# A change to a kernel

A Trainium2 kernel in raw Bass. Each change is traced through the code before it is run; then its result is given, and at the end why.

## The inputs

From the reference program:

~~~python
D_MODEL = 1024
BATCH = 1
SEQ = 128
DEPTH = 2
DEC_BATCH = 1
DEC_SEQ = 256
PAST_LEN = 128
GRID_W = 64
A_WIDTH = D_MODEL // 4
B_WIDTH = D_MODEL // 4
C_WIDTH = D_MODEL // 2
MIX_WIDTH = A_WIDTH + B_WIDTH + C_WIDTH
N_HEADS_ATTN = 8
HEAD_DIM = C_WIDTH // N_HEADS_ATTN
POOL_WINDOWS = (2, 4, 8, 16)
N_POOL_GROUPS = 4
POOL_GROUP_C = B_WIDTH // N_POOL_GROUPS
NA_ROWS_MAX = 8
NA_COLS = 16
NA_QB = NA_COLS
NA_KB = 2 * NA_COLS
PEER_HEADS = 8
PEER_KEYS = 128
PEER_EXPERTS = PEER_KEYS * PEER_KEYS
PEER_TOPK = 16
PEER_QDIM = 256
PEER_HALF = PEER_QDIM // 2
PEER_CHUNK = 128
IN_COLS = 3 * A_WIDTH + B_WIDTH + 3 * C_WIDTH
IN_SPLITS = [A_WIDTH, 2 * A_WIDTH, 3 * A_WIDTH, 3 * A_WIDTH + B_WIDTH,
             3 * A_WIDTH + B_WIDTH + C_WIDTH, 3 * A_WIDTH + B_WIDTH + 2 * C_WIDTH]
N_MOD = 6
EPS = 1e-6
NEG_INF = -1e30
kernel_name = 'hybrid_conv_pool_natten_peer_diffusion_step'
_drawn_inputs = setup_inputs
def setup_inputs(seed: int = 0) -> dict:
    key = jax.random.key(seed)
    ks = jax.random.split(key, 21)
    nrm = jax.random.normal
    f32 = jnp.float32
    D = D_MODEL
    return {
        'x_prompt': nrm(ks[0], (BATCH, SEQ, D), f32),
        'x_sample': nrm(ks[1], (DEC_BATCH, DEC_SEQ, D), f32),
        'c': nrm(ks[2], (DEC_BATCH, D), f32),
        'cache_k': nrm(ks[3], (DEC_BATCH, DEPTH, N_HEADS_ATTN, PAST_LEN, HEAD_DIM), f32),
        'cache_v': nrm(ks[4], (DEC_BATCH, DEPTH, N_HEADS_ATTN, PAST_LEN, HEAD_DIM), f32),
        'c_ctx': nrm(ks[5], (D,), f32),
        'norm1_g': 1.0 + 0.1 * nrm(ks[6], (DEPTH, D), f32),
        'norm2_g': 1.0 + 0.1 * nrm(ks[7], (DEPTH, D), f32),
        'w_ada': nrm(ks[8], (DEPTH, D, N_MOD * D), f32) * (0.5 * D ** -0.5),
        'b_ada': 0.02 * nrm(ks[9], (DEPTH, N_MOD * D), f32),
        'w_in': nrm(ks[10], (DEPTH, D, IN_COLS), f32) * D ** -0.5,
        'conv_w': nrm(ks[11], (DEPTH, 3, A_WIDTH), f32) * 3 ** -0.5,
        'pool_w': nrm(ks[12], (DEPTH, N_POOL_GROUPS, POOL_GROUP_C, POOL_GROUP_C), f32) * POOL_GROUP_C ** -0.5,
        'pool_scale': 1.0 + 0.1 * nrm(ks[13], (DEPTH, B_WIDTH), f32),
        'rpb': 0.1 * nrm(ks[14], (DEPTH, N_HEADS_ATTN, 2 * NA_ROWS_MAX - 1, 2 * NA_COLS - 1), f32),
        'w_out': nrm(ks[15], (DEPTH, MIX_WIDTH, D), f32) * MIX_WIDTH ** -0.5,
        'peer_wq': nrm(ks[16], (DEPTH, D, PEER_HEADS * PEER_QDIM), f32) * D ** -0.5,
        'peer_subkeys': nrm(ks[17], (DEPTH, PEER_HEADS, 2, PEER_KEYS, PEER_HALF), f32) * PEER_HALF ** -0.5,
        'peer_u': nrm(ks[18], (DEPTH, PEER_EXPERTS, D), f32) * D ** -0.5,
        'peer_v': nrm(ks[19], (DEPTH, PEER_EXPERTS, D), f32) * 0.5,
        'final_g': 1.0 + 0.1 * nrm(ks[20], (D,), f32),
    }
def setup_inputs(seed=0):
    import zlib
    import numpy as np
    out = dict(_drawn_inputs(seed))
    spreads = {}
    factors = {'rpb': 7.575}
    for name, (base, spread) in spreads.items():
        noise = np.random.default_rng([zlib.crc32(name.encode()), seed]).standard_normal(out[name].shape)
        drawn = base * np.exp(spread * noise) if base else spread * noise
        out[name] = __import__('jax').numpy.asarray(drawn.astype(out[name].dtype))
    for name, factor in factors.items():
        out[name] = (out[name] * factor).astype(out[name].dtype)
    return out
~~~

## The kernel

This version passes the check below. Parts that the changes do not touch are left out, as marked.

~~~python
from contextlib import ExitStack
import numpy as np
import concourse.bass as bass
from concourse import mybir
F32 = mybir.dt.float32
F32R = mybir.dt.float32r
U32 = mybir.dt.uint32
BF16 = mybir.dt.bfloat16
ALU = mybir.AluOpType
ACT = mybir.ActivationFunctionType
AX = mybir.AxisListType
P = 128
D = 1024
KC = D // P
DEPTH = 2
TCTX, TLAT = 128, 256
T = TCTX + TLAT
TB = T // P
SEGS = ((0, TCTX), (TCTX, T))
EPS = 1e-6
WCOLS = 256
AW = D // 4
CW = D // 2
NH, HD = 8, 64
SCALE = HD ** -0.5
# ... lines 26 to 29 left out
PAD = 8
PW = T + 4 * PAD
SEG_AT = (PAD, TCTX + 3 * PAD)
# ... lines 33 to 35 left out
G = 4
NG = NB // G
NEG = -3.0e38
ROW_ADA, ROW_G1, ROW_G2, ROW_PS, ROW_CONV, ROW_FG, NROWS = 0, 48, 56, 64, 66, 72, 80
SH1, SC1, GT1, SH2, SC2, GT2 = (KC * i for i in range(6))
C_ID, C_ONE, C_IOTA, C_RCNT = 0, 128, 256, 384
NCONST = C_RCNT + 2 * T
# ... lines 43 to 51 stand in the diff
WR = 4
AR = 4
U_PER = NB // 2
V_PER = 2 * NG
SP_OUT0, SP_WQ0 = 2 * N_IN, 2 * (N_IN + N_OUT)
# ... lines 57 to 64 stand in the diff
PIECES = 8
GATE_PIECES = {0: (0, 1, 2), 1: (3, 4, 5), 2: (6, 7)}
TAIL_PIECES = {2: (3,), 3: (4,)}
ROUTE_STEPS = 16
BASE = 16512
class Signal:
    def __init__(self, nc, ctx, name, per, credit=0):
        self.sem = ctx.enter_context(nc.semaphore(name))
        self.per, self.credit = per, credit
    def at(self, l, k):
        return l * self.per + (self.credit + k)
class Chain:
    def __init__(self, eng, sig, base, per):
        self.eng, self.sem, self.base, self.per, self.n = eng, sig.sem, base, per, 0
    def then(self, ins, passed=None):
        self.n += 1
        ins.then_inc(self.sem, 1)
        self.eng.wait_ge(self.sem, self.base + self.n)
        if passed is not None:
            self.eng.sem_inc(passed.sem, 1)
    def close(self):
        assert self.n == self.per, (self.n, self.per)
def build(nc, x_t, c_t, c_rows, vecs_t, w_ada, w_mod, w_in, w_out, w_q, subkeys_t, u_t, v_t, bias_t, pool_t, ck_t, cv_t, consts,
          y_t, k_t, v_n):
    ctx = ExitStack()
    place = [BASE]
    def at(name, shape, dtype=F32, offset=None):
        size = (2 if dtype == BF16 else 4) * int(np.prod(shape[1:]))
        if offset is None:
            offset = place[0]
            place[0] += -(-size // 32) * 32
        assert offset + size <= nc.sbuf_usable_end, (name, offset + size)
        return nc.alloc_sbuf_tensor_at(name, list(shape), dtype, offset=offset)
# ... lines 98 to 102 left out
    vecs = at("vecs", [P, NROWS])
# ... lines 104 to 111 left out
    h_hi = at("h_hi", [P, KC, T], F32R)
    h_lo = at("h_lo", [P, KC, T], F32R)
    u_hi = at("u_hi", [P, 2, KC, P], F32R)
    u_lo = at("u_lo", [P, 2, KC, P], F32R)
    arena = place[0]
    branch = at("branch", [P, 6, T])
    pool_in = at("pool_in", [P, 2, PW])
    pool_s = at("pool_s", [P, 2, PW])
    pool_r = at("pool_r", [P, 2, PW])
    pool_d = at("pool_d", [P, 2, T])
    conv_u = at("conv_u", [P, 2, T])
    qT = at("qT", [P, 4, T])
    kT = at("kT", [P, 4, T])
    vN = at("vN", [P, TB, CW])
    y = at("y", [P, KC, T])
    cV = at("cV", [P, CW])
    cKT = at("cKT", [P, 4, P])
    bias = at("bias", [P, 2, NH, TLAT])
    norm_t = at("norm_t", [P, 3, T])
    pool_blk = at("pool_blk", [P, 2, P])
    mod_raw = at("mod_raw", [P, 8 * P])
    pr = at("pr", [P, 3, KEYS])
    prT = at("prT", [P, 2, 3, P])
    rcnt = at("rcnt", [P, 2, T])
    place[0] = arena
    act_h = at("act_h", [P, AR, T])
    hidden_end = place[0]
    s_sb = at("s_sb", [P, HP, NK])
    s_all = at("s_all", [P, TB - 1, HP, NK])
# ... lines 141 to 155 left out
    place[0] = hidden_end
# ... lines 157 to 167 left out
    ps = ctx.enter_context(nc.psum_tensor([P, 8, 512], F32))
# ... lines 169 to 171 left out
    ones = cst[:, C_ONE:C_ONE + P]
    iota = cst[:, C_IOTA:C_IOTA + P]
    def S(name, per, credit=0):
        return Signal(nc, ctx, name, per, credit)
# ... lines 176 to 181 left out
    vec_rdy = S("vec_rdy", 1)
    w_ld = [S(f"w_ld{i}", 16 * FILLS) for i in range(WR)]
    mix_ld = S("mix_ld", 16)
    w_used = S("w_used", W_PER[0])
    sq_rdy = S("sq_rdy", 2 * KC)
# ... lines 187 to 193 left out
    ada_evac = S("ada_evac", 2)
    ada_tr = S("ada_tr", 2)
    mods_rdy = S("mods_rdy", 2)
    mods_ch = S("mods_ch", 2)
    sh_rdy = S("sh_rdy", 3 * 4)
# ... lines 199 to 206 stand in the diff
    pad_rdy = S("pad_rdy", 1)
    poolw_ld = S("poolw_ld", 16)
# ... lines 209 to 216 stand in the diff
    nmax_rdy = S("nmax_rdy", NU)
    exp_rdy = S("exp_rdy", NU, credit=3)
    pr_rdy = S("pr_rdy", NU)
    t_mm = S("t_mm", NU)
    t_evac = S("t_evac", NU, credit=2)
    o_mm = S("o_mm", NU)
    o_evac = S("o_evac", NU, credit=1)
    xo_mm = S("xo_mm", KC)
    xo_evac = S("xo_evac", KC, credit=2)
# ... lines 226 to 251 left out
    NV = 2 * NB
# ... lines 253 to 271 left out
    block = ctx.enter_context(nc.Block())
    def seg_cols(v):
        return slice(SEGS[v][0], SEGS[v][1])
    def ada_tile(slot):
# ... lines 276 to 282 stand in the diff
    def split_source(l, M):
        return wring[:, split_tile(l, M) % WR, :, (M % 2) * P:(M % 2 + 1) * P]
    def mods_wait(eng, l, which):
        if l == 0:
            eng.wait_ge(mods_rdy.sem, which + 1)
# ... lines 288 to 308 left out
    def _(sp):
        for sig in g_st:
            sp.sem_inc(sig.sem, sig.credit)
        for sig in act_st:
            sp.sem_inc(sig.sem, sig.credit)
        sp.dma_start(cst[:], consts[:, 0:C_RCNT]).then_inc(const_ld.sem, 16)
        sp.dma_start(c_in[:], c_t).then_inc(c_ld.sem, 16)
        sp.dma_start(vec_all[:], vecs_t).then_inc(vec_ld.sem, 16)
# ... lines 317 to 328 stand in the diff
                if n < WR:
                    sp.wait_ge(vlo_rdy.sem, vlo_rdy.at(l, G * (n + 1 - WR)))
                else:
                    sp.wait_ge(w_used.sem, w_used.at(l, n + 1 - WR))
# ... lines 333 to 339 left out
            for n in range(WR):
                sp.wait_ge(w_used.sem, w_used.at(l, W_PER[l] + n + 1 - WR))
# ... lines 342 to 416 left out
        for pair in range(4):
# ... lines 418 to 422 left out
    def _(pool):
        nc.gpsimd.memset(silu_c[:], 0.0).then_inc(zero_rdy.sem, 1)
        def next_modulation():
# ... lines 426 to 451 left out
            pool.sem_inc(next_mods_rdy.sem, 1)
        for l in range(DEPTH):
            pool.wait_ge(xa_evac.sem, xa_evac.at(l, 0))
            pool.sem_inc(pool_passed.sem, 1)
            pool.dma_start(rcnt[:].rearrange("p b t -> p (b t)"), consts[:, C_RCNT:]).then_inc(mix_ld.sem, 16)
            nc.gpsimd.memset(pool_in[:], 0.0).then_inc(pad_rdy.sem, 1)
            pool.dma_start(pool_blk[:], pool_t[l]).then_inc(poolw_ld.sem, 16)
# ... lines 459 to 465 stand in the diff
            pool.wait_ge(kv_st.sem, kv_st.at(l, 32))
            pool.sem_inc(pool_passed.sem, 1)
            if l == 0:
                next_modulation()
    @block.tensor
    def _(pe):
        for sig in (gq_mm, h_mm, v_mm):
            pe.sem_inc(sig.sem, sig.credit)
        def sums(N, blocks):
            for k in blocks:
                pe.wait_ge(sq_rdy.sem, N * KC + (k + 1))
                last = nc.tensor.matmul(ps[:, 5, 0:T], ones, h[:, k], start=(k == 0), stop=(k == KC - 1))
                if k == KC - 1:
                    last.then_inc(sum_mm.sem, 1)
        pe.wait_ge(const_ld.sem, 16)
        for l in range(DEPTH):
            pe.wait_ge(silu_rdy.sem, 1)
# ... lines 483 to 486 left out
            def modulation(n, t, banks):
                tile_in(n)
                w = ada_tile(n % WR)
                cols, half = divmod(t, 2)
                out = slice((cols % 4) * P, (cols % 4 + 1) * P)
                for k in range(KC // 2):
                    for j in range(4):
                        last = nc.tensor.matmul(ps[32 * j:32 * j + 32, banks[cols // 4], out],
                                                silu_c[:, half * (KC // 2) + k], w[:, k, j * P:(j + 1) * P],
                                                start=(half == 0 and k == 0),
                                                stop=(half == 1 and k == KC // 2 - 1))
                last.then_inc(w_used.sem, 1)
            def modulation_turned(part_, banks):
                pe.wait_ge(ada_evac.sem, ada_evac.at(l, part_ + 1))
                for i, bank in enumerate(banks):
                    for k in range(4):
                        at_ = (4 * i + k) * P
                        last = nc.tensor.transpose(ps[:, bank, k * P:(k + 1) * P], mod_raw[:, at_:at_ + P], ident)
                last.then_inc(ada_tr.sem, 1)
            if l == 0:
                for n in range(N_ADA1):
                    modulation(n, n, (6,))
# ... lines 509 to 535 stand in the diff
                    for k in range(KC):
# ... lines 537 to 554 stand in the diff
                q = qT[rows, head // 2, q_cols]
                pe.wait_ge(exp_rdy.sem, exp_rdy.at(l, n - 2))
                bank = s_bank(n)
                if b == 0:
                    nc.tensor.matmul(ps[:, bank, 0:P], q, kT[rows, head // 2, 0:TCTX], start=True, stop=True) \
# ... lines 560 to 566 left out
            scores(0)
            scores(1)
# ... lines 569 to 578 stand in the diff
                    pe.wait_ge(t_evac.sem, t_evac.at(l, n - 1))
                    for k in range(blocks):
                        last = nc.tensor.transpose(ps[:, 2 + n % 2, k * P:(k + 1) * P],
                                                   pr[:, n % 3, k * P:(k + 1) * P], ident)
                    last.then_inc(t_mm.sem, 1)
                if n >= 1:
                    m = n - 1
                    head, b, blocks, _ = unit(m)
                    pair = slice((head // 2) * P, (head // 2 + 1) * P)
                    values = [vN[:, 0, pair]] if b == 0 else [vN[:, 1, pair], vN[:, 2, pair], cV[:, pair]]
                    pe.wait_ge(t_evac.sem, t_evac.at(l, m + 1))
                    pe.wait_ge(o_evac.sem, o_evac.at(l, m))
# ... lines 591 to 594 left out
            pe.wait_ge(o_evac.sem, o_evac.at(l, NU))
            column_blocks(SP_OUT0, KC, xo_mm, xo_evac, 1,
                          after=lambda m: sums(2 * l + 1, [m - 2] if m >= 2 else []))
# ... lines 598 to 600 left out
            def route_scores(tb):
                for n in range(4):
# ... lines 603 to 610 left out
                    if tb == TB - 1 and n % 2:
                        pe.wait_ge(sc_mm.sem, sc_mm.at(l, 4 * tb + n + 1))
                        pe.sem_inc(w_used.sem, 1)
# ... lines 614 to 646 left out
            def unit_step(i, n, last_units):
# ... lines 648 to 650 left out
                pe.wait_ge(vlo_rdy.sem, M + (1 + vlo_rdy.credit))
# ... lines 652 to 655 left out
                for tb in range(TB):
                    cols = slice(tb * P, (tb + 1) * P)
# ... lines 658 to 664 left out
            pe.sem_inc(pe_passed.sem, 1)
# ... lines 666 to 675 left out
        sums(2 * DEPTH, range(KC))
    @block.scalar
    def _(act):
        for sig in (pj_evac, exp_rdy, t_evac, o_evac, pq_evac, s_next, gq_evac, gelu_rdy):
            act.sem_inc(sig.sem, sig.credit)
        def squares(x_in, l, rise, blocks=range(KC)):
            for k in blocks:
                act.wait_ge(x_in.sem, x_in.at(l, rise + k + 1))
                nc.scalar.activation(h[:, k], x[:, k], ACT.Square).then_inc(sq_rdy.sem, 1)
        def root(N):
            act.wait_ge(var_rdy.sem, N + 1)
            nc.scalar.activation(norm_t[:, 1], norm_t[:, 0], ACT.Sqrt).then_inc(std_rdy.sem, 1)
        def high(l, i, src, pair):
            blocks = slice(2 * pair, 2 * pair + 2)
            nc.scalar.copy(h_hi[:, blocks], src[:, blocks]).then_inc(sh_rdy.sem, 1)
        def columns_high(l, M):
            n = split_tile(l, M)
            act.wait_ge(w_ld[n % WR].sem, w_ld[n % WR].at(l, 16 * (n // WR + 1)))
            nc.scalar.copy(u_hi[:, M % 2], split_source(l, M)).then_inc(ch_rdy.sem, 1)
        def norm(N, l, which):
            if which is not None:
                mods_wait(act, l, which)
            for pair in range(4):
                k = 2 * pair
                act.wait_ge(xn_rdy.sem, N * 4 + (pair + 1))
                if which is None:
                    last = nc.scalar.activation(h[:, k], h[:, k], ACT.Copy, scale=vecs[:, ROW_FG + k:ROW_FG + k + 1])
                else:
                    shift = (SH1, SH2)[which]
                    for v in range(2):
                        last = nc.scalar.activation(h[:, k, seg_cols(v)], h[:, k, seg_cols(v)], ACT.Identity,
                                                    scale=gs[l][:, which, k, v:v + 1],
                                                    bias=mods[l][:, shift + k, v:v + 1])
                last.then_inc(h_rdy.sem, 1)
                if which is not None:
                    act.wait_ge(h_rdy.sem, N * 4 + (pair + 1))
                    act.wait_ge(hv_rdy.sem, N * 4 + (pair + 1))
# ... lines 713 to 717 left out
        for l in range(DEPTH):
# ... lines 719 to 721 left out
            nc.scalar.copy(vecs[:], vec_all[:, l]).then_inc(vec_rdy.sem, 1)
            root(2 * l)
            if l == 0:
                act.wait_ge(w_used.sem, w_used.at(l, N_ADA1))
                nc.scalar.copy(mod_raw[:, 0:4 * P], ps[:, 6]).then_inc(ada_evac.sem, 1)
# ... lines 727 to 775 stand in the diff
                    act.wait_ge(t_mm.sem, t_mm.at(l, m + 1))
                    if m >= 2:
                        act.wait_ge(o_mm.sem, o_mm.at(l, m - 1))
                    nc.scalar.copy(prT[:, m % 2].rearrange("p k q -> p (k q)")[:, 0:cols],
                                   ps[:, 2 + m % 2, 0:cols]).then_inc(t_evac.sem, 1)
                if n >= 2:
                    m = n - 2
                    head, _, _, q_cols = unit(m)
                    rows = slice((head % 2) * HD, (head % 2 + 1) * HD)
# ... lines 785 to 793 stand in the diff
                squares(xo_evac, l, 0, (m,))
            root(2 * l + 1)
            norm(2 * l + 1, l, 1)
            act.wait_ge(kv_st.sem, kv_st.at(l, 32))
            for m in range(HP):
                act.wait_ge(pq_mm.sem, pq_mm.at(l, m + 1))
                nc.scalar.copy(pq[:, m], ps[:, m % 2, 0:T]).then_inc(pq_evac.sem, 1)
                if m < HP - 2:
                    columns_high(l, SP_WQ0 + 2 + m)
            for tb in range(TB):
                to = s_sb if tb == 0 else s_all[:, tb - 1]
# ... lines 805 to 808 left out
            def hidden_step(jb, s, split=True, gelu=True):
                J = l * NB + (jb * 8 + s)
                if gelu:
                    p = (s - 1) % AR
                    act.wait_ge(h_mm.sem, J + h_mm.credit)
# ... lines 814 to 816 left out
                if split:
# ... lines 818 to 820 left out
                    act.wait_ge(h_mm.sem, J + h_mm.credit)
# ... lines 822 to 825 left out
            def last_gelu(jb):
                act.wait_ge(h_mm.sem, l * NB + (jb * 8 + h_mm.credit))
                act.wait_ge(act_st[AR - 1].sem, act_st[AR - 1].at(l, 0) + (jb * (8 // AR) - 1) * 16)
                nc.scalar.activation(act_h[:, AR - 1], ps[:, 7, 0:T], ACT.Gelu_apprx_tanh).then_inc(gelu_rdy.sem, 1)
# ... lines 830 to 886 left out
    def _(dve):
        for sig in (xo_evac, vlo_rdy, xa_evac):
            dve.sem_inc(sig.sem, sig.credit)
        V = nc.vector
        def norm(N, which, before=None):
# ... lines 892 to 932 left out
        for l in range(DEPTH):
            def modulation(which, banks, scale, gain):
                dve.wait_ge(ada_tr.sem, ada_tr.at(l, which + 1))
                dve.wait_ge(vec_rdy.sem, vec_rdy.at(l, 1))
                ch = Chain(dve, mods_ch, mods_ch.at(l, which), 1)
                for i, bank in enumerate(banks):
                    rows = slice(16 * (which + i), 16 * (which + i + 1))
                    last = V.tensor_tensor(mods[0][:, rows], ps[:, bank].rearrange("p (j v) -> p j v", v=32)[:, :, 0:2],
                                           vecs[:, rows].unsqueeze(2).to_broadcast([P, 16, 2]), ALU.add)
                ch.then(last)
                ch.close()
                V.scalar_tensor_tensor(gs[0][:, which], mods[0][:, scale:scale + KC], 1.0,
                                       vecs[:, gain:gain + KC].unsqueeze(2).to_broadcast([P, KC, 2]),
# ... lines 946 to 952 stand in the diff
                dve.wait_ge(ch_rdy.sem, ch_rdy.at(l, M + 1))
                V.tensor_tensor(u_lo[:, M % 2], split_source(l, M), u_hi[:, M % 2].bitcast(F32), ALU.subtract) \
                    .then_inc(cl_rdy.sem, 1)
            def ahead():
                if l == 0:
                    modulation(0, (6,), SC1, ROW_G1)
                columns_low(0)
                columns_low(1)
# ... lines 961 to 1018 stand in the diff
                    head, b, _, _ = unit(n)
                    keys = P if b == 0 else KEYS
                    dve.wait_ge(s_mm.sem, s_mm.at(l, n + 1))
# ... lines 1022 to 1037 stand in the diff
                    dve.wait_ge(exp_rdy.sem, exp_rdy.at(l, m + 1))
# ... lines 1039 to 1045 stand in the diff
                add_gated(l, GT1, k % 2, k, xo_evac)
                columns_low(SP_OUT0 + 2 + k)
            norm(2 * l + 1, 1)
            for pair in range(4):
# ... lines 1050 to 1061 left out
            with dve.Fori(0, TB) as tb:
# ... lines 1063 to 1066 left out
                dve.sem_inc(dve_passed.sem, 1)
# ... lines 1068 to 1268 left out
def column_tiles(w, n):
    return w.reshape(DEPTH, KC, P, -1, n).transpose(0, 3, 2, 1, 4).reshape(DEPTH, -1, P, KC * n)
def laid_out(x_prompt, x_sample, c, cache_k, cache_v, c_ctx, norm1_g, norm2_g, w_ada, b_ada, w_in, conv_w, pool_w,
             pool_scale, rpb, w_out, peer_wq, peer_subkeys, peer_u, peer_v, final_g):
    x_t = np.concatenate([x_prompt[0], x_sample[0]]).T.reshape(KC, P, T).transpose(1, 0, 2)
    c_t = np.stack([c_ctx, c[0]]).reshape(2, KC, P).transpose(2, 0, 1)
    rows = [np.concatenate([b_ada[l], norm1_g[l], norm2_g[l], pool_scale[l], conv_w[l].reshape(-1), final_g])
            for l in range(DEPTH)]
    vecs_t = np.stack(rows).reshape(DEPTH, NROWS, P).transpose(2, 0, 1)
    ada = w_ada[0].reshape(2, KC // 2, P, 12, 512).transpose(3, 0, 2, 1, 4).reshape(24, P, -1)
    mod = w_ada[1].reshape(D, N_MOD, 2, P).transpose(1, 3, 2, 0).reshape(N_MOD, P, -1)
    c_rows = np.stack([c_ctx, c[0]]).reshape(1, 2 * D)
# ... lines 1281 to 1284 left out
    for g in range(4):
        half = slice((g % 2) * 64, (g % 2) * 64 + 64)
# ... lines 1287 to 1293 stand in the diff
OUTS = [("y_t", (P, KC, T)), ("k_t", (DEPTH, P, 4, TCTX)), ("v_n", (DEPTH, TCTX, CW))]
def kernel(**inputs):
# ... lines 1296 to 1315 left out
~~~

## The check

Each version is built for the chip and then run in the instruction-level simulator with its race detector on. The run must end, and the outputs must be finite and agree with the reference within bounds. A version can fail by a data race, a semaphore race, a deadlock, NaN or inf, wrong values, a read of memory that it has not written, or a refusal by the build. The simulator fills memory that was never written with NaN and refuses most reads of bytes that still belong to an earlier tile.

## Change 1, to the kernel above

~~~diff
--- before.py
+++ after.py
@@ -43,9 +43,17 @@
 N_ADA1, N_ADA2, N_IN, N_OUT, N_WQ = 8, 16, 10, 4, 8
 N_MOD = 24
 MOD_UNIT = 32
-W_IN0 = (N_ADA1, 0)
-W_ADA2 = (W_IN0[0] + N_IN, None)
-W_OUT0 = (W_ADA2[0] + N_ADA2, N_IN)
+IN_TILES = (4, 5, 6, 7, 8, 9, 3, 0, 1, 2)
+FILL = (6, 7, 0, 1, 4, 5, 2, 3)
+N_QK, N_V = 8, 2 * TB
+N_FIRST = N_QK + N_V
+SP_FILL = N_QK + 4
+ADA_BEHIND = (3, 3, 3, 3, 2, 2, 0, 0, 0, 0)
+W_IN = (tuple(N_ADA1 + i + sum(ADA_BEHIND[:i]) for i in range(N_IN)), tuple(range(N_IN)))
+W_ADA2 = tuple(W_IN[0][i] + 1 + a for i in range(N_IN) for a in range(ADA_BEHIND[i]))
+ADA_AFTER = {1: (0, 1, 2), 3: (3, 4, 5), 5: (6, 7, 8), 7: (9, 10, 11), 8: (12,), 9: (13,), 11: (14,), 12: (15,)}
+PAIRS = ((0, 1, 2, 3), (2, 1, 0, 3), (0, 1, 2, 3))
+W_OUT0 = (N_ADA1 + N_IN + N_ADA2, N_IN)
 W_WQ0 = tuple(n + N_OUT for n in W_OUT0)
 W_SK0 = tuple(n + N_WQ for n in W_WQ0)
 W_PER = tuple(n + 2 for n in W_SK0)
@@ -57,8 +65,6 @@
 N_SPLIT = SP_WQ0 + 2 * N_WQ
 assert all(n % WR == 0 for n in W_PER) and U_PER % WR == 0 and V_PER % WR == 0
 FILLS = (W_PER[0] + U_PER + V_PER) // WR
-ADA_TURN = 18
-OUT_AHEAD = 21
 TOPK_STEPS, GATE_STEPS = 24, 16
 TB_TURNS = (TOPK_STEPS + GATE_STEPS) // 8
 EXP_STEP = 16
@@ -199,8 +205,8 @@
     sl_rdy = S("sl_rdy", 3 * 4)
     ch_rdy = S("ch_rdy", N_SPLIT)
     cl_rdy = S("cl_rdy", N_SPLIT)
-    pj_mm = S("pj_mm", 22)
-    pj_evac = S("pj_evac", 22, credit=2)
+    pj_mm = S("pj_mm", N_FIRST + KC)
+    pj_evac = S("pj_evac", N_FIRST + KC, credit=2)
     kv_st = S("kv_st", 32)
     cache_ld = S("cache_ld", 32)
     bias_ld = S("bias_ld", 16)
@@ -209,8 +215,9 @@
     conv_ch = S("conv_ch", 4)
     pool_ch = S("pool_ch", 6)
     pd_rdy = S("pd_rdy", 1)
-    pool_mm = S("pool_mm", 1)
-    branch_rdy = S("branch_rdy", 1)
+    pool_mm = S("pool_mm", 2)
+    pool_evac = S("pool_evac", 2)
+    branch_rdy = S("branch_rdy", 2)
     NU = 3 * NH
     s_mm = S("s_mm", NU)
     att_ch = S("att_ch", 2 * NU)
@@ -276,7 +283,7 @@
         return wring[:, slot].rearrange("p k n -> p (k n)").rearrange("p (k n) -> p k n", k=KC // 2)
     def split_tile(l, M):
         if M < SP_OUT0:
-            return W_IN0[l] + M // 2
+            return W_IN[l][M // 2]
         if M < SP_WQ0:
             return W_OUT0[l] + (M - SP_OUT0) // 2
         return W_WQ0[l] + (M - SP_WQ0) // 2
@@ -317,12 +324,16 @@
         sp.dma_start(x[:], x_t).then_inc(x_ld.sem, 16)
         for l in range(DEPTH):
             for n in range(W_PER[l]):
-                for first, count, ada in ((0, N_ADA1, 0), (W_ADA2[0], N_ADA2, N_ADA1)):
-                    if l == 0 and first <= n < first + count:
-                        tile = w_ada[n - first + ada]
-                for first, count, src in ((W_IN0[l], N_IN, w_in), (W_OUT0[l], N_OUT, w_out), (W_WQ0[l], N_WQ, w_q)):
-                    if first <= n < first + count:
-                        tile = src[l, n - first]
+                if l == 0 and n < N_ADA1:
+                    tile = w_ada[n]
+                elif l == 0 and n in W_ADA2:
+                    tile = w_ada[N_ADA1 + W_ADA2.index(n)]
+                elif n in W_IN[l]:
+                    tile = w_in[l, W_IN[l].index(n)]
+                elif n < W_WQ0[l]:
+                    tile = w_out[l, n - W_OUT0[l]]
+                elif n < W_SK0[l]:
+                    tile = w_q[l, n - W_WQ0[l]]
                 dst = wring[:, n % WR].rearrange("p k n -> p (k n)")
                 if n >= W_SK0[l]:
                     tile, dst = subkeys_t[l, n - W_SK0[l]], dst[:, 0:8 * P]
@@ -459,7 +470,7 @@
             pool.dma_start(bias[:].rearrange("p a h k -> p (a h k)"), bias_t[l]).then_inc(bias_ld.sem, 16)
             pool.dma_start(cKT[:].rearrange("p k m -> p (k m)"), ck_t[l]).then_inc(cache_ld.sem, 16)
             pool.dma_start(cV[:], cv_t[l]).then_inc(cache_ld.sem, 16)
-            pool.wait_ge(pj_evac.sem, pj_evac.at(l, 22))
+            pool.wait_ge(pj_evac.sem, pj_evac.at(l, N_FIRST))
             pool.sem_inc(pool_passed.sem, 1)
             pool.dma_start(v_n[l], vN[:, 0]).then_inc(kv_st.sem, 16)
             pool.dma_start(k_t[l], kT[:, :, 0:TCTX]).then_inc(kv_st.sem, 16)
@@ -509,27 +520,33 @@
                 modulation_turned(0, (6,))
             def columns_split(M):
                 pe.wait_ge(cl_rdy.sem, cl_rdy.at(l, M + 1))
-                if M % 2:
+                if M % 2 and not (l == 0 and M < SP_FILL):
                     pe.sem_inc(w_used.sem, 1)
             def column_blocks(first, count, mm, evac, moving, after=None):
+                order = [2 * pair + b for pair in PAIRS[moving] for b in range(2)]
                 for m in range(count):
                     columns_split(first + m)
                     pe.wait_ge(evac.sem, evac.at(l, m - 1))
-                    for k in range(KC):
-                        if m == 0 and k % 2 == 0:
-                            pe.wait_ge(sl_rdy.sem, sl_rdy.at(l, 4 * moving + k // 2 + 1))
+                    for i, k in enumerate(order):
+                        if m == 0 and i % 2 == 0:
+                            pe.wait_ge(sl_rdy.sem, sl_rdy.at(l, 4 * moving + i // 2 + 1))
                         for n, (w, hx) in enumerate(((u_hi, h_lo), (u_hi, h_hi), (u_lo, h_hi))):
                             last = nc.tensor.matmul(ps[:, m % 2, 0:T], w[:, m % 2, k], hx[:, k],
-                                                    start=(k == 0 and n == 0), stop=(k == KC - 1 and n == 2))
+                                                    start=(i == 0 and n == 0), stop=(i == KC - 1 and n == 2))
+                            if i == n == 0 and m % 2 and l == 0 and moving == 0:
+                                last.then_inc(w_used.sem, 1)
                     last.then_inc(mm.sem, 1)
                     if after is not None:
                         after(m)
-            column_blocks(0, 16, pj_mm, pj_evac, 0)
+            def ada_after(block):
+                for t in ADA_AFTER.get(block, ()) if l == 0 else ():
+                    modulation(W_ADA2[t], t, (4, 7))
+            column_blocks(0, N_QK, pj_mm, pj_evac, 0, after=ada_after)
             for n in range(2):
-                columns_split(16 + 2 * n)
-                columns_split(17 + 2 * n)
+                columns_split(N_QK + 2 * n)
+                columns_split(N_QK + 1 + 2 * n)
                 for tb in range(TB):
-                    m = 16 + n * TB + tb
+                    m = N_QK + n * TB + tb
                     cols = slice(tb * P, (tb + 1) * P)
                     out = ps[:, m % 2, 0:WCOLS].rearrange("p (b n) -> p b n", b=2)
                     pe.wait_ge(pj_evac.sem, pj_evac.at(l, m - 1))
@@ -537,18 +554,32 @@
                         for i, (hx, w) in enumerate(((h_lo, u_hi), (h_hi, u_hi), (h_hi, u_lo))):
                             last = nc.tensor.matmul(out, hx[:, k, cols], w[:, :, k],
                                                     start=(k == 0 and i == 0), stop=(k == KC - 1 and i == 2))
+                            if k == i == tb == 0 and l == 0:
+                                last.then_inc(w_used.sem, 1)
                     last.then_inc(pj_mm.sem, 1)
+                    ada_after(m)
             if l == 0:
                 pe.wait_ge(mods_rdy.sem, 1)
             pe.wait_ge(poolw_ld.sem, poolw_ld.at(l, 16))
-            pe.wait_ge(vec_rdy.sem, vec_rdy.at(l, 1))
-            pe.wait_ge(pd_rdy.sem, pd_rdy.at(l, 1))
-            for b, bank in enumerate((4, 7)):
-                last = nc.tensor.matmul(ps[:, bank, 0:T], pool_blk[:, b], pool_d[:, b], start=True, stop=True)
-            last.then_inc(pool_mm.sem, 1)
-            pe.wait_ge(pj_evac.sem, pj_evac.at(l, 22))
+            pe.wait_ge(pj_evac.sem, pj_evac.at(l, N_FIRST))
             pe.wait_ge(cache_ld.sem, cache_ld.at(l, 32))
-            pe.wait_ge(branch_rdy.sem, branch_rdy.at(l, 1))
+            def fill(j, third):
+                if third == 0:
+                    columns_split(SP_FILL + j)
+                    pe.wait_ge(pj_evac.sem, pj_evac.at(l, N_FIRST + j - 1))
+                    if j >= 6:
+                        pe.wait_ge(pool_evac.sem, pool_evac.at(l, j - 5))
+                for k in ((0, 1, 2), (3, 4, 5), (6, 7))[third]:
+                    for n, (w, hx) in enumerate(((u_hi, h_lo), (u_hi, h_hi), (u_lo, h_hi))):
+                        last = nc.tensor.matmul(ps[:, (4, 7)[j % 2], 0:T], w[:, j % 2, k], hx[:, k],
+                                                start=(k == 0 and n == 0), stop=(k == KC - 1 and n == 2))
+                if third == 2:
+                    last.then_inc(pj_mm.sem, 1)
+            def pool_mix(b):
+                pe.wait_ge(pd_rdy.sem, pd_rdy.at(l, 1))
+                pe.wait_ge(pj_evac.sem, pj_evac.at(l, N_FIRST + 5 + b))
+                nc.tensor.matmul(ps[:, (4, 7)[b], 0:T], pool_blk[:, b], pool_d[:, b], start=True, stop=True) \
+                    .then_inc(pool_mm.sem, 1)
             def scores(n):
                 head, b, _, q_cols = unit(n)
                 rows = slice((head % 2) * HD, (head % 2 + 1) * HD)
@@ -569,10 +600,14 @@
             for n in range(NU + 1):
                 if n + 2 < NU:
                     scores(n + 2)
-                if l == 0 and n < N_ADA2:
-                    modulation(W_ADA2[0] + n, n, (4, 7))
-                if l == 0 and n == ADA_TURN:
+                if l == 0 and n == 0:
                     modulation_turned(1, (4, 7))
+                if l == 0 and n == 1:
+                    pe.wait_ge(mods_rdy.sem, 2)
+                if n >= 1:
+                    fill(*divmod(n - 1, 3))
+                if n in (17, 20):
+                    pool_mix((17, 20).index(n))
                 if n < NU:
                     head, b, blocks, _ = unit(n)
                     pe.wait_ge(pr_rdy.sem, pr_rdy.at(l, n + 1))
@@ -727,49 +762,47 @@
             columns_high(l, 0)
             columns_high(l, 1)
             norm(2 * l, l, 0)
-            for m in range(22):
+            for m in range(N_FIRST):
                 act.wait_ge(pj_mm.sem, pj_mm.at(l, m + 1))
                 src = ps[:, m % 2, 0:T]
+                if m < 4:
+                    last = nc.scalar.activation(qT[:, m], src, ACT.Copy, scale=SCALE)
+                elif m < N_QK:
+                    last = nc.scalar.copy(kT[:, m - 4], src)
+                else:
+                    n, tb = divmod(m - N_QK, TB)
+                    last = nc.scalar.copy(vN[:, tb, n * WCOLS:(n + 1) * WCOLS], ps[:, m % 2, 0:WCOLS])
+                last.then_inc(pj_evac.sem, 1)
+                if m < N_QK:
+                    columns_high(l, m + 2)
+                if m in (N_QK + TB - 1, N_FIRST - 1):
+                    M = SP_FILL - 2 if m < N_FIRST - 1 else SP_FILL
+                    columns_high(l, M)
+                    columns_high(l, M + 1)
+            def fill_evac(j):
+                act.wait_ge(pj_mm.sem, pj_mm.at(l, N_FIRST + j + 1))
+                m, src = FILL[j], ps[:, (4, 7)[j % 2], 0:T]
                 if m < 6:
                     last = nc.scalar.copy(branch[:, m], src)
-                elif m < 8:
+                else:
                     if m == 6:
                         act.wait_ge(pad_rdy.sem, pad_rdy.at(l, 1))
                     for v in range(2):
                         w = SEGS[v][1] - SEGS[v][0]
                         last = nc.scalar.copy(pool_in[:, m - 6, SEG_AT[v]:SEG_AT[v] + w], src[:, seg_cols(v)])
-                elif m < 12:
-                    last = nc.scalar.activation(qT[:, m - 8], src, ACT.Copy, scale=SCALE)
-                elif m < 16:
-                    last = nc.scalar.copy(kT[:, m - 12], src)
-                else:
-                    n, tb = divmod(m - 16, TB)
-                    last = nc.scalar.copy(vN[:, tb, n * WCOLS:(n + 1) * WCOLS], ps[:, m % 2, 0:WCOLS])
                 last.then_inc(pj_evac.sem, 1)
-                if m < 16:
-                    columns_high(l, m + 2)
-                if m == 18:
-                    columns_high(l, 18)
-                    columns_high(l, 19)
+            if l == 0:
+                act.wait_ge(w_used.sem, w_used.at(l, W_ADA2[-1] + 1))
+                for i, bank in enumerate((4, 7)):
+                    last = nc.scalar.copy(mod_raw[:, i * 4 * P:(i + 1) * 4 * P], ps[:, bank])
+                last.then_inc(ada_evac.sem, 1)
             for n in range(NU + 2):
-                if n == 0:
-                    act.wait_ge(branch_rdy.sem, branch_rdy.at(l, 1))
-                    high(l, 1, y, 0)
-                    high(l, 1, y, 1)
-                if n == OUT_AHEAD:
-                    columns_high(l, SP_OUT0)
-                    columns_high(l, SP_OUT0 + 1)
                 if n < NU:
                     keys = P if unit(n)[1] == 0 else KEYS
                     act.wait_ge(nmax_rdy.sem, nmax_rdy.at(l, n + 1))
                     nc.scalar.activation(pr[:, n % 3, 0:keys], ps[:, s_bank(n), 0:keys], ACT.Exp,
                                          bias=stat[:, n % 3, 1:2], accum_out=stat[:, n % 3, 2:3]) \
                         .then_inc(exp_rdy.sem, 1)
-                if l == 0 and n == ADA_TURN:
-                    act.wait_ge(w_used.sem, w_used.at(l, W_ADA2[0] + N_ADA2))
-                    for i, bank in enumerate((4, 7)):
-                        last = nc.scalar.copy(mod_raw[:, i * 4 * P:(i + 1) * 4 * P], ps[:, bank])
-                    last.then_inc(ada_evac.sem, 1)
                 if 1 <= n <= NU:
                     m = n - 1
                     cols = unit(m)[2] * P
@@ -785,9 +818,23 @@
                     act.wait_ge(o_mm.sem, o_mm.at(l, m + 1))
                     nc.scalar.copy(y[rows, 4 + head // 2, q_cols], ps[rows, 5, 0:P]) \
                         .then_inc(o_evac.sem, 1)
-                if n in (NU // 2 + 1, NU + 1):
+                if n >= 3 and n % 3 == 0:
+                    fill_evac(n // 3 - 1)
+                if n >= 5 and n % 3 == 2 and n // 3 <= 6:
+                    columns_high(l, SP_FILL + 1 + n // 3)
+                if n == NU // 2 + 1:
                     act.wait_ge(o_evac.sem, o_evac.at(l, n - 1))
-                    high(l, 1, y, 2 if n < NU else 3)
+                    high(l, 1, y, 2)
+                if n == NU - 2:
+                    columns_high(l, SP_OUT0)
+                    act.wait_ge(branch_rdy.sem, branch_rdy.at(l, 1))
+                    high(l, 1, y, 1)
+                if n == NU + 1:
+                    columns_high(l, SP_OUT0 + 1)
+                    act.wait_ge(branch_rdy.sem, branch_rdy.at(l, 2))
+                    high(l, 1, y, 0)
+                    act.wait_ge(o_evac.sem, o_evac.at(l, NU))
+                    high(l, 1, y, 3)
             for m in range(KC):
                 act.wait_ge(xo_mm.sem, xo_mm.at(l, m + 1))
                 columns_high(l, SP_OUT0 + 2 + m)
@@ -946,7 +993,7 @@
                                        ALU.add, ALU.mult).then_inc(mods_rdy.sem, 1)
             def low(i, src, pair):
                 blocks = slice(2 * pair, 2 * pair + 2)
-                dve.wait_ge(sh_rdy.sem, sh_rdy.at(l, 4 * i + pair + 1))
+                dve.wait_ge(sh_rdy.sem, sh_rdy.at(l, 4 * i + PAIRS[i].index(pair) + 1))
                 V.tensor_tensor(h_lo[:, blocks], src[:, blocks], h_hi[:, blocks].bitcast(F32), ALU.subtract) \
                     .then_inc(sl_rdy.sem, 1)
             def columns_low(M):
@@ -961,58 +1008,68 @@
             norm(2 * l, 0, before=ahead)
             for pair in range(4):
                 low(0, h, pair)
-            for M in range(2, 10):
+            for M in range(2, SP_FILL + 2):
                 columns_low(M)
-            dve.wait_ge(pj_evac.sem, pj_evac.at(l, 6))
-            ch = Chain(dve, conv_ch, conv_ch.at(l, 0), 4)
-            ch.then(V.tensor_tensor(conv_u[:], branch[:, 4:6], branch[:, 0:2], ALU.mult))
-            columns_low(10)
             def tap(w, b):
                 return vecs[:, ROW_CONV + 2 * w + b:ROW_CONV + 2 * w + b + 1]
-            for b in range(2):
-                last = V.tensor_scalar(y[:, b], conv_u[:, b], tap(1, b), None, ALU.mult)
-            ch.then(last)
-            columns_low(11)
-            for w, to, of in ((0, 1, 0), (2, 0, 1)):
-                for b in range(2):
-                    for lo, hi in SEGS:
-                        n = hi - lo - 1
-                        out = y[:, b, lo + to:lo + to + n]
-                        last = V.scalar_tensor_tensor(out, conv_u[:, b, lo + of:lo + of + n], tap(w, b), out,
-                                                      ALU.mult, ALU.add)
-                ch.then(last)
-                columns_low(12 if w == 0 else 13)
-            ch.close()
-            V.tensor_tensor(y[:, 0:2], y[:, 0:2], branch[:, 2:4], ALU.mult)
-            dve.wait_ge(pj_evac.sem, pj_evac.at(l, 8))
-            ch = Chain(dve, pool_ch, pool_ch.at(l, 0), 6)
-            ch.then(V.tensor_tensor(pool_s[:, :, 1:PW], pool_in[:, :, 0:PW - 1], pool_in[:, :, 1:PW], ALU.add))
-            columns_low(14)
-            ch.then(V.tensor_tensor(pool_r[:, :, 2:PW - 1], pool_s[:, :, 1:PW - 2], pool_s[:, :, 3:PW], ALU.add))
-            columns_low(15)
-            ch.then(V.tensor_tensor(pool_s[:, 1, 4:PW - 3], pool_r[:, 1, 2:PW - 5], pool_r[:, 1, 6:PW - 1], ALU.add))
-            ch.then(V.tensor_tensor(pool_r[64:P, 1, 8:PW - 7], pool_s[64:P, 1, 4:PW - 11], pool_s[64:P, 1, 12:PW - 3],
-                                    ALU.add))
-            columns_low(16)
-            ch.then(V.tensor_copy(pool_s[64:P, :, PAD:PW - PAD], pool_r[64:P, :, PAD:PW - PAD]))
-            dve.wait_ge(mix_ld.sem, mix_ld.at(l, 16))
-            for v, (lo, hi) in enumerate(SEGS):
-                cols = slice(SEG_AT[v], SEG_AT[v] + hi - lo)
-                last = V.tensor_tensor(pool_d[:, :, lo:hi], pool_s[:, :, cols], rcnt[:, :, lo:hi], ALU.mult)
-            ch.then(last)
-            ch.close()
-            columns_low(17)
-            for v, (lo, hi) in enumerate(SEGS):
-                cols = slice(SEG_AT[v], SEG_AT[v] + hi - lo)
-                last = V.tensor_tensor(pool_d[:, :, lo:hi], pool_d[:, :, lo:hi], pool_in[:, :, cols], ALU.subtract)
-            last.then_inc(pd_rdy.sem, 1)
-            columns_low(18)
-            columns_low(19)
-            dve.wait_ge(pool_mm.sem, pool_mm.at(l, 1))
-            for b, bank in enumerate((4, 7)):
-                last = V.tensor_scalar(y[:, 2 + b], ps[:, bank, 0:T], vecs[:, ROW_PS + b:ROW_PS + b + 1], None,
-                                       ALU.mult)
-            last.then_inc(branch_rdy.sem, 1)
+            pool_c = Chain(dve, pool_ch, pool_ch.at(l, 0), 6)
+            conv_c = Chain(dve, conv_ch, conv_ch.at(l, 0), 4)
+            def branch_step(n):
+                if n == 7:
+                    dve.wait_ge(pj_evac.sem, pj_evac.at(l, N_FIRST + 2))
+                    pool_c.then(V.tensor_tensor(pool_s[:, :, 1:PW], pool_in[:, :, 0:PW - 1], pool_in[:, :, 1:PW],
+                                                ALU.add))
+                if n == 8:
+                    pool_c.then(V.tensor_tensor(pool_r[:, :, 2:PW - 1], pool_s[:, :, 1:PW - 2], pool_s[:, :, 3:PW],
+                                                ALU.add))
+                if n == 10:
+                    pool_c.then(V.tensor_tensor(pool_s[:, 1, 4:PW - 3], pool_r[:, 1, 2:PW - 5], pool_r[:, 1, 6:PW - 1],
+                                                ALU.add))
+                    pool_c.then(V.tensor_tensor(pool_r[64:P, 1, 8:PW - 7], pool_s[64:P, 1, 4:PW - 11],
+                                                pool_s[64:P, 1, 12:PW - 3], ALU.add))
+                if n == 11:
+                    pool_c.then(V.tensor_copy(pool_s[64:P, :, PAD:PW - PAD], pool_r[64:P, :, PAD:PW - PAD]))
+                    dve.wait_ge(mix_ld.sem, mix_ld.at(l, 16))
+                    for v, (lo, hi) in enumerate(SEGS):
+                        cols = slice(SEG_AT[v], SEG_AT[v] + hi - lo)
+                        last = V.tensor_tensor(pool_d[:, :, lo:hi], pool_s[:, :, cols], rcnt[:, :, lo:hi], ALU.mult)
+                    pool_c.then(last)
+                    pool_c.close()
+                if n == 13:
+                    for v, (lo, hi) in enumerate(SEGS):
+                        cols = slice(SEG_AT[v], SEG_AT[v] + hi - lo)
+                        last = V.tensor_tensor(pool_d[:, :, lo:hi], pool_d[:, :, lo:hi], pool_in[:, :, cols],
+                                               ALU.subtract)
+                    last.then_inc(pd_rdy.sem, 1)
+                if n in (17, 20):
+                    b = (17, 20).index(n)
+                    dve.wait_ge(pool_mm.sem, pool_mm.at(l, b + 1))
+                    last = V.tensor_scalar(y[:, 2 + b], ps[:, (4, 7)[b], 0:T], vecs[:, ROW_PS + b:ROW_PS + b + 1], None,
+                                           ALU.mult)
+                    last.then_inc(pool_evac.sem, 1)
+                    if b == 1:
+                        dve.wait_ge(pool_evac.sem, pool_evac.at(l, 2))
+                        dve.sem_inc(branch_rdy.sem, 1)
+                if n == 19:
+                    dve.wait_ge(pj_evac.sem, pj_evac.at(l, N_FIRST + 6))
+                    conv_c.then(V.tensor_tensor(conv_u[:], branch[:, 4:6], branch[:, 0:2], ALU.mult))
+                if n == 21:
+                    for b in range(2):
+                        last = V.tensor_scalar(y[:, b], conv_u[:, b], tap(1, b), None, ALU.mult)
+                    conv_c.then(last)
+                if n in (22, 23):
+                    w, to, of = ((0, 1, 0), (2, 0, 1))[n - 22]
+                    for b in range(2):
+                        for lo, hi in SEGS:
+                            size = hi - lo - 1
+                            out = y[:, b, lo + to:lo + to + size]
+                            last = V.scalar_tensor_tensor(out, conv_u[:, b, lo + of:lo + of + size], tap(w, b), out,
+                                                          ALU.mult, ALU.add)
+                    conv_c.then(last)
+                if n == 24:
+                    conv_c.close()
+                    dve.wait_ge(pj_evac.sem, pj_evac.at(l, N_FIRST + KC))
+                    V.tensor_tensor(y[:, 0:2], y[:, 0:2], branch[:, 2:4], ALU.mult).then_inc(branch_rdy.sem, 1)
             ch = Chain(dve, att_ch, att_ch.at(l, 0), 2 * NU)
             for n in range(NU + 1):
                 if n < NU:
@@ -1022,16 +1079,8 @@
                     ch.then(V.reduce_max(stat[:, n % 3, 0:1], ps[:, s_bank(n), 0:keys], AX.X))
                     V.tensor_scalar(stat[:, n % 3, 1:2], stat[:, n % 3, 0:1], -1.0, None, ALU.mult) \
                         .then_inc(nmax_rdy.sem, 1)
-                if l == 0 and n == ADA_TURN + 2:
+                if l == 0 and n == 0:
                     modulation(1, (4, 7), SC2, ROW_G2)
-                if n == 2:
-                    low(1, y, 0)
-                    low(1, y, 1)
-                if n == NU // 2 + 2:
-                    low(1, y, 2)
-                if n == OUT_AHEAD:
-                    columns_low(SP_OUT0)
-                    columns_low(SP_OUT0 + 1)
                 if n >= 1:
                     m = n - 1
                     keys = P if unit(m)[1] == 0 else KEYS
@@ -1039,7 +1088,18 @@
                     ch.then(V.reciprocal(stat[:, m % 3, 3:4], stat[:, m % 3, 2:3]))
                     V.tensor_scalar(pr[:, m % 3, 0:keys], pr[:, m % 3, 0:keys], stat[:, m % 3, 3:4], None,
                                     ALU.mult).then_inc(pr_rdy.sem, 1)
+                branch_step(n)
+                if n >= 6 and n % 3 == 0 and n <= 21:
+                    columns_low(SP_FILL + n // 3)
+                if n == NU // 2 + 2:
+                    low(1, y, 2)
+                if n == NU - 2:
+                    columns_low(SP_OUT0)
+                if n == NU - 1:
+                    low(1, y, 1)
             ch.close()
+            columns_low(SP_OUT0 + 1)
+            low(1, y, 0)
             low(1, y, 3)
             for k in range(KC):
                 dve.wait_ge(xo_mm.sem, xo_mm.at(l, k + 1))
@@ -1287,7 +1347,7 @@
         pool_t[:, half, g // 2, half] = pool_w[:, g]
     ck_t = cache_k[0].transpose(0, 1, 3, 2).reshape(DEPTH, 4, P, P).transpose(0, 2, 1, 3).reshape(DEPTH, P, CW)
     cv_t = cache_v[0].transpose(0, 2, 1, 3).reshape(DEPTH, P, CW)
-    return [x_t, c_t, c_rows, vecs_t, ada, mod, column_tiles(w_in, WCOLS), column_tiles(w_out, WCOLS),
+    return [x_t, c_t, c_rows, vecs_t, ada, mod, column_tiles(w_in, WCOLS)[:, list(IN_TILES)], column_tiles(w_out, WCOLS),
             column_tiles(peer_wq, WCOLS), sk, u_t, v_t, bias_layout(rpb), pool_t, ck_t, cv_t, constants()]
 NAMES = ["x_t", "c_t", "c_rows", "vecs_t", "w_ada", "w_mod", "w_in", "w_out", "w_q", "subkeys_t", "u_t", "v_t", "bias_t", "pool_t",
          "ck_t", "cv_t", "consts"]
~~~

### Trace

1. Hunks in order.
- Constants: `IN_TILES`, `FILL`, `W_IN`, `ADA_AFTER`, `PAIRS`, `SP_FILL` are new; `W_ADA2` is redefined; `ADA_TURN` and `OUT_AHEAD` go.
- Signals: `pj_mm`/`pj_evac` become `N_FIRST + KC`; `pool_mm` and `branch_rdy` become 2; `pool_evac` is new.
- `split_tile` and the SP loads: slots of `wring`, and `w_used`.
- GpSimd: waits `pj_evac` at `N_FIRST`.
- PE: `columns_split`, `column_blocks`, `ada_after`; `fill` and `pool_mix` on banks 4 and 7 inside attention, `fill` reading `u_hi`, `u_lo`, `h_hi`, `h_lo`.
- ScalarE: first evacuations, `fill_evac`, `mod_raw` copy moved, `high` calls moved.
- VectorE: `low` index, `branch_step`, `columns_low` and `low` calls moved.
- Host: `w_in` tiles permuted.

2. Tile numbers. `N_FIRST` = 8 + 6 = 14, and 14 + 8 = 22, the old per-layer count. The prefix sums of `ADA_BEHIND` are 0,3,6,9,12,14,16,16,16,16, so `W_IN[0]` = 8,12,16,20,24,27,30,31,32,33. `W_ADA2` = 9-11, 13-15, 17-19, 21-23, 25, 26, 28, 29, which is 16 tiles. `W_OUT0[0]` = 34. No overlap and no hole.

3. Is `w_used` raised in tile order? Block 1's first matmul makes 9, the modulations 0-2 after it make 12, block 3 makes 13, and so on to block 7 (21) and its modulations (24). Block 8 makes 25, then 26 and 27 after blocks 8 and 9. Block 11 makes 28, then 29 and 30. The order agrees with step 2.

4. Can a sequencer `pe.sem_inc(w_used.sem, 1)` overtake a matmul's increment? The first such one in layer 0 is at M = 13, PE iteration n = 4. PE passed `ada_evac` in iteration 0, and ScalarE raised that only after `w_used` reached 30. The matmul increments had all landed. Closed.

5. Does the first phase deadlock? At ScalarE m = 0, `columns_high(l, 2)` needs tile 12, whose load needs `w_used` 9. That comes from block 1's first matmul, which needs only `cl_rdy` 2 and the credit of `pj_evac`. At m = 6, M = 8 needs tile 24, so `w_used` 21, block 7's first matmul; that needs M = 7, split at m = 5. At m = 10 tile 27 needs 24, present after block 7's modulations. No cycle.

6. Banks 4 and 7. The modulations end at 30, ScalarE copies them to `mod_raw`, PE turns them at n = 0, and VectorE reads them in `modulation(1, ...)`. PE waits `mods_rdy` 2 at n = 1 before fill 0. Fill j waits `pj_evac.at(l, N_FIRST + j - 1)`, which with credit 2 means fill j-2 is evacuated. `pool_mix(0)` at n = 17 uses bank 4 between fill 4 (n = 13-15) and fill 6 (n = 19-21), which waits `pool_evac` 1. `pool_mix(1)` at n = 20 sits in bank 7 after fill 5, and fill 7 waits `pool_evac` 2. Closed.

7. Ring of `u_hi`. M = 14 is written at ScalarE n = 5, after `fill_evac(0)` at n = 3 waited for fill 0. M = 19 comes at n = 20, after `fill_evac(5)` at n = 18. VectorE's `columns_low` at n = 6, 9, ..., 21 follows through `ch_rdy`. PE fill 2 at n = 7 finds M = 14 ready. Closed.

8. Who owns `h_hi` and `h_lo` during attention? Fill reads `hx[:, k]` for all eight k from these two buffers, over n = 1..24:
`for k in ((0, 1, 2), (3, 4, 5), (6, 7))[third]:`
It needs the normalised h. ScalarE still runs, at n = NU // 2 + 1 = 13,
`act.wait_ge(o_evac.sem, o_evac.at(l, n - 1))` and `high(l, 1, y, 2)`.
The body of `high` is `nc.scalar.copy(h_hi[:, blocks], src[:, blocks])` with blocks 4 and 5. There is one `h_hi`, `[P, KC, T]`, with no second slot.

9. Is that copy ordered with the fills? Fill 3 is complete, since `fill_evac(3)` at n = 12 waited for it. Fill 4, third 1, is PE iteration n = 14 (divmod(13, 3) = (4, 1)) and reads k = 3, 4, 5. What PE has waited on by then:
- `scores(16)` waits 14 exps, the last made early in ScalarE n = 13.
- PE n = 13 waited `pr_rdy` 14, which follows the same exp.
- It waited `t_evac` 13, raised in ScalarE n = 13 before `high`.
- It waited `o_evac.at(l, 12)`, credit 1 plus 12, whose last increment is unit 11, also before `high`.
- Fill 4's own wait, `N_FIRST + 3`, is met by fills up to 2.

None follows the `high` copy, and the copy waits for nothing PE does at n = 14. `sh_rdy` is waited only by VectorE's `low`, and `sl_rdy` only in `column_blocks`. The Trainium skill's overview calls engines independent processors and unsynchronised access to the same memory a hazard. The write of `h_hi[:, 4:6]` and the read by fill 4 are unordered.

10. More of the same. VectorE's `low(1, y, 2)` at n = 14 writes `h_lo[:, 4:6]`; fill 4 reads it in PE n = 14 with no wait on `sl_rdy`. `high(l, 1, y, 1)` at n = 22 writes blocks 2 and 3 while fill 7 (n = 22-24) reads k = 2 and 3. Both layers do it. Whichever way timing falls, fills 5-7 multiply `y` data in blocks 4 and 5, so the values are also wrong.

11. Column order. Fill M = 16, 17 is index 8, and `IN_TILES[8]` is 1, i.e. column blocks 2 and 3. `FILL[4]`, `FILL[5]` are 4, 5, so those land in `branch[:, 4:6]`. M = 18, 19 gives blocks 4 and 5 to `branch[:, 2:4]`. The removed code stored block m in `branch[:, m]`. The convolution input and the final gate are exchanged: a second fault, in values only.

12. `branch_step`. n = 7 waits 16 evacuations, so both `pool_in` blocks are there. n = 19 waits six fills; `fill_evac(5)` is ScalarE n = 18. n = 24 waits `N_FIRST + KC`; `fill_evac(7)` is ScalarE n = 24, waiting for fill 7 third 2, issued in PE n = 24 after `pr_rdy` 24, a VectorE n = 24 event earlier in that iteration than the branch step. No cycle. `branch_rdy` 1 is raised after `pool_evac` 2, and 2 only by the later conv product.

13. Ranking. The unordered write and read of `h_hi` (ScalarE n = 13 against PE n = 14, layer 0) needs no particular schedule to be unordered, and the race detector meets it during the run. The exchanged conv columns and the overwritten operands show only in the outputs at the end. No deadlock and no semaphore race was found ahead of it. The forecast is a data race.

Verdict before the run: it fails with a data race (chance of passing: 3 in 100).

### Result

The version failed with a data race.

~~~text
RaceCondition: Single-core race (core 0)
READ(h_hi_62) without proper synchronization with prior op WRITE(h_hi_62) which is Activation instruction #103, but this READ is only synchronized with Activation instructions through #102.
Prior Instruction I-9793 : ACT TensorCopy wait:S[o_evac]>=13 out=[dt.float32r@h_hi_62_set+1536:[[3072, 128], [1, 768]]] in=[dt.float32@y_75_set+1536:[[3072, 128], [1, 768]]]  update:S[sh_rdy]++1
Current Instruction I-2493 :  PE Matmult out=[dt.float32@ps_113_set+2048:[[4096, 128], [1, 384]]] in=[dt.float32r@h_hi_62_set+1536:[[3072, 128], [1, 384]], dt.float32r@u_hi_64_set+512:[[2048, 128], [1, 128]]] start_tensor_calc=False stop_tensor_calc=False tile_size=(128, 128) tile_position=(0, 0) 
~~~

## Trying a fix

Steps 8 and 9 found it: wait `S[o_evac]>=13` marks I-9793 as `high(l, 1, y, 2)`, writing elements 1536 to 2303, blocks 4 and 5. I-2493 is the fill's k = 4 read. The splits must follow fill 7; the exchanged tiles of step 11 are mended too.

~~~diff
--- before.py
+++ after.py
@@ -44,5 +44,5 @@
 N_MOD = 24
 MOD_UNIT = 32
-IN_TILES = (4, 5, 6, 7, 8, 9, 3, 0, 1, 2)
+IN_TILES = (4, 5, 6, 7, 8, 9, 3, 0, 2, 1)
 FILL = (6, 7, 0, 1, 4, 5, 2, 3)
 N_QK, N_V = 8, 2 * TB
@@ -823,16 +823,14 @@
                 if n >= 5 and n % 3 == 2 and n // 3 <= 6:
                     columns_high(l, SP_FILL + 1 + n // 3)
-                if n == NU // 2 + 1:
-                    act.wait_ge(o_evac.sem, o_evac.at(l, n - 1))
-                    high(l, 1, y, 2)
                 if n == NU - 2:
                     columns_high(l, SP_OUT0)
+                if n == NU + 1:
+                    columns_high(l, SP_OUT0 + 1)
+                    act.wait_ge(o_evac.sem, o_evac.at(l, NU))
+                    high(l, 1, y, 2)
                     act.wait_ge(branch_rdy.sem, branch_rdy.at(l, 1))
                     high(l, 1, y, 1)
-                if n == NU + 1:
-                    columns_high(l, SP_OUT0 + 1)
                     act.wait_ge(branch_rdy.sem, branch_rdy.at(l, 2))
                     high(l, 1, y, 0)
-                    act.wait_ge(o_evac.sem, o_evac.at(l, NU))
                     high(l, 1, y, 3)
             for m in range(KC):
@@ -1092,12 +1090,10 @@
                 if n >= 6 and n % 3 == 0 and n <= 21:
                     columns_low(SP_FILL + n // 3)
-                if n == NU // 2 + 2:
-                    low(1, y, 2)
                 if n == NU - 2:
                     columns_low(SP_OUT0)
-                if n == NU - 1:
-                    low(1, y, 1)
             ch.close()
             columns_low(SP_OUT0 + 1)
+            low(1, y, 2)
+            low(1, y, 1)
             low(1, y, 0)
             low(1, y, 3)
~~~

`fill_evac(7)` at ScalarE n = 24 waits for the last fill matmul, so every `high` at n = 25 follows all reads of `h_hi`; each `low` follows through `sh_rdy`. The order 2, 1, 0, 3 still matches `PAIRS[1]`, and the counts stay four. VectorE reaches its `low` calls after raising `branch_rdy` 2, so no cycle arises. `IN_TILES` now puts tile 2 into `branch[:, 4:6]`. Remaining risk: hidden buffer overlaps with the longer-lived branch data. Chance of passing: 80 in 100.

The patched version passed the check.

The run confirms that both reported and predicted overlaps are gone and values agree; no chip ran it. `IN_TILES` was not tested alone. The patch cures the fault but gives up splitting blocks 2 to 5 of `y` during attention; the fills stay there. "The splits must follow fill 7" is too strong: blocks 4 and 5 are last read in its third 1, and a separate operand buffer would need no such wait.

## Why change 1 failed

An operand buffer may be overwritten only after its last reader, and engines are ordered only by semaphores; the code gives the first half, the Trainium skill's overview the second. Before the change every input projection ended first: ScalarE ran all 22 evacuations and waited `branch_rdy` before any mix split. A chip would be harmed: fills 5 to 7 are issued after the copy and multiply `y` data.

The trace in hindsight. The forecast of a data race was right. Steps 8 and 9 decided it and hold. The result settles that no semaphore already passed covers the copy.

Step 10's overlaps, in `h_lo` and in blocks 2 and 3, follow from the code but were not reported. Step 11's exchange is real in the failing version. The patched version does not have it, since `IN_TILES` there ends in 2, 1.

To carry over. When matmuls are moved later into a phase that prepares the next operand, list every write in that phase to bytes that they read and find, for each that replaces a value they need, an ordering that puts it after the last read of those bytes, or give it another buffer. Check also that a permuted weight order still matches the destination index table.
